# A change to a kernel

A Trainium2 kernel in Tile for eight cores. Each change is traced through the code before it is run; then its result is given, and at the end why.

## The inputs

From the reference program:

~~~python
D_MODEL = 1024
BATCH = 1
SEQ = 512
DEPTH = 1
CHUNK = 64
N_META = 16
QBLK = 128
SB_HEADS = 8
SB_HEAD_DIM = D_MODEL // SB_HEADS
DF_HEADS = 8
DF_HEAD_DIM = D_MODEL // (2 * DF_HEADS)
SB_W = SB_HEADS * SB_HEAD_DIM
DF_QK_W = DF_HEADS * 2 * DF_HEAD_DIM
DF_V_W = DF_HEADS * 2 * DF_HEAD_DIM
IN_W = 3 * SB_W + 2 * DF_QK_W + DF_V_W
D_FF = -(-(8 * D_MODEL) // (3 * 256)) * 256
EPS = 1e-6
kernel_name = 'hybrid_stickbreak_diffattn_block'
_drawn_inputs = setup_float32
def setup_float32(seed: int = 0) -> dict:
    key = jax.random.key(0)
    ks = jax.random.split(key, 20)
    f32 = jnp.float32
    nrm = lambda k, shape, scale: (jax.random.normal(k, shape, f32) * scale)
    gain = lambda k, shape: 1.0 + 0.05 * jax.random.normal(k, shape, f32)
    return {
        'x': jax.random.normal(ks[0], (BATCH, SEQ, D_MODEL), f32),
        'meta': nrm(ks[1], (N_META, D_MODEL), 1.0),
        'norm_mix_g': gain(ks[2], (DEPTH, D_MODEL)),
        'w_in': nrm(ks[3], (DEPTH, D_MODEL, IN_W), D_MODEL ** -0.5),
        'w_gate': nrm(ks[4], (DEPTH, D_MODEL, 2 * D_MODEL), D_MODEL ** -0.5),
        'b_gate': nrm(ks[5], (DEPTH, 2 * D_MODEL), 0.1),
        'lam_q1': nrm(ks[6], (DEPTH, DF_HEAD_DIM), 0.1),
        'lam_k1': nrm(ks[7], (DEPTH, DF_HEAD_DIM), 0.1),
        'lam_q2': nrm(ks[8], (DEPTH, DF_HEAD_DIM), 0.1),
        'lam_k2': nrm(ks[9], (DEPTH, DF_HEAD_DIM), 0.1),
        'subln_g': gain(ks[10], (DEPTH, 2 * DF_HEAD_DIM)),
        'w_br_sb': nrm(ks[11], (DEPTH, SB_W, D_MODEL), SB_W ** -0.5),
        'w_br_df': nrm(ks[12], (DEPTH, DF_V_W, D_MODEL), DF_V_W ** -0.5),
        'w_out': nrm(ks[13], (DEPTH, D_MODEL, D_MODEL), D_MODEL ** -0.5),
        'norm_ffn_g': gain(ks[14], (DEPTH, D_MODEL)),
        'w_ffn_gate': nrm(ks[15], (DEPTH, D_MODEL, D_FF), D_MODEL ** -0.5),
        'w_ffn_up': nrm(ks[16], (DEPTH, D_MODEL, D_FF), D_MODEL ** -0.5),
        'w_ffn_down': nrm(ks[17], (DEPTH, D_FF, D_MODEL), D_FF ** -0.5),
        'norm_final_g': gain(ks[18], (D_MODEL,)),
    }
def setup_float32(seed=0):
    import zlib
    import numpy as np
    out = dict(_drawn_inputs(seed))
    spreads = {}
    factors = {'lam_q1': 172.336, 'lam_k2': 200.0, 'lam_k1': 8.0}
    for name, (base, spread) in spreads.items():
        noise = np.random.default_rng([zlib.crc32(name.encode()), seed]).standard_normal(out[name].shape)
        drawn = base * np.exp(spread * noise) if base else spread * noise
        out[name] = __import__('jax').numpy.asarray(drawn.astype(out[name].dtype))
    for name, factor in factors.items():
        out[name] = (out[name] * factor).astype(out[name].dtype)
    return out
def setup_inputs():
    return {k: jnp.asarray(v).astype(jnp.bfloat16) for k, v in setup_float32(0).items()}
~~~

## The kernel

This version passes the check below. Lines that stand in the diff are not repeated here, as marked.

~~~python
from contextlib import ExitStack
import concourse.bass as bass
from concourse import mybir
from concourse.masks import make_identity
BF = mybir.dt.bfloat16
F32 = mybir.dt.float32
AF = mybir.ActivationFunctionType
ALU = mybir.AluOpType
AX = mybir.AxisListType
ENG = mybir.EngineType
ALL = ("core_a", "core_b", "hbm")
NEG = -1.0e30
EPS = 1e-6
LNEXP = "natural_log_exp_and_others"
def input_shard_spec():
    return {
        "w_gate": (None, None, ALL),
        "b_gate": (None, ALL),
        "w_ffn_gate": (None, None, ALL),
        "w_ffn_up": (None, None, ALL),
        "w_ffn_down": (None, ALL, None),
    }
def kernel(tc, ins, outs):
    nc = tc.nc
    V, S, G, T, Y = nc.vector, nc.scalar, nc.gpsimd, nc.tensor, nc.sync
    pid = nc.partition_id()
    x, meta = ins["x"], ins["meta"]
    HB = [(0, 128), (128, 128), (256, 96)]
# ... lines 29 to 49 stand in the diff
        wv = cp.tile([128, 8, 256], BF, name="wv", tag="u1")
        wgt = cp.tile([128, 8, 256], BF, name="wgt", tag="u2")
        w_in = {n: cp.tile([128, 8, 128], BF, name=f"w_{n}") for n in ("qs", "ks", "qd", "kd")}
        lamv = cp.tile([128, 4, 64], BF, name="lamv")
        def load_in(dst, s):
            Y.dma_start(out=dst, in_=ins["w_in"][0, :, bass.ds(pid * 128 + s * 1024, 128)].rearrange("(k p) c -> p k c", p=128))
        def load_full(name, tagged=None):
            t = cp.tile([128, 8, 1024], BF, name=f"w_{name}")
            for q in range(4):
                Y.dma_start(out=t[:, 2 * q:2 * q + 2, :],
                            in_=ins[name][0, 256 * q:256 * q + 256, :].rearrange("(k p) c -> p k c", p=128))
            return t
        with tc.manual_schedule(engines={ENG.SP}):
            Y.dma_start(out=xt[0][16:128, :], in_=x[0, 0:112, :])
            Y.dma_start(out=xt[0][0:16, :], in_=meta[:, :])
            Y.dma_start(out=vecs[0:8, :], in_=ins["norm_mix_g"][0].rearrange("(k p) -> k p", p=128))
            Y.dma_start(out=xt[1][:], in_=x[0, 112:240, :])
            Y.dma_start(out=xt[2][:], in_=x[0, 240:368, :])
            Y.dma_start(out=xt[3][:], in_=x[0, 368:496, :])
            Y.dma_start(out=xt[4][0:16, :], in_=x[0, 496:512, :])
            load_in(w_in["ks"][:], 1)
            load_in(w_in["qs"][:], 0)
            load_in(w_in["qd"][:], 3)
            load_in(w_in["kd"][:], 4)
            load_in(wv[:, :, 0:128], 2)
            load_in(wv[:, :, 128:256], 5)
            Y.dma_start(out=vecs[8:16, :], in_=ins["norm_ffn_g"][0].rearrange("(k p) -> k p", p=128))
            Y.dma_start(out=vecs[16:18, :], in_=ins["b_gate"][0].rearrange("(k p) -> k p", p=128))
            Y.dma_start(out=vecs[18:19, :], in_=ins["subln_g"][:, :])
            for i, n in enumerate(("lam_q1", "lam_k1", "lam_q2", "lam_k2")):
                Y.dma_start(out=lamv[:, i, :], in_=ins[n][0:1, :].to_broadcast([128, 64]))
# ... lines 81 to 90 stand in the diff
        idb = cp.tile([128, 128], BF, name="idb")
        make_identity(nc, idb[:])
        onesf = cp.tile([128, 128], F32, name="onesf")
        G.memset(onesf[:], 1.0)
        idf = cp.tile([128, 128], F32, name="idf")
        V.tensor_copy(idf[:], idb[:])
        epst = cp.tile([128, 1], F32, name="epst")
# ... lines 98 to 104 stand in the diff
        V.memset(ssq[:], 1.0)
        nones = cp.tile([128, 128], BF, name="nones")
        G.memset(nones[:], -1.0)
        ntri = cp.tile([128, 128], BF, name="ntri")
        G.affine_select(out=ntri[:], in_=nones[:], pattern=[[-1, 128]], compare_op=ALU.is_gt,
                        fill=0.0, base=0, channel_multiplier=1)
        zer = cp.tile([128, 144], BF, name="zer")
        G.memset(zer[:], 0.0)
        cmask = cp.tile([128, 144], BF, name="cmask")
        G.affine_select(out=cmask[:], in_=zer[:], pattern=[[1, 144]], compare_op=ALU.is_gt,
                        fill=NEG, base=0, channel_multiplier=-1)
        vv = cp.tile([128, 5, 256], BF, name="vv")
        G.memset(vv[:, 4, :], 0.0)
        ks = cp.tile([128, 640], BF, name="ks")
        G.memset(ks[:, 528:640], 0.0)
        stab = cp.tile([128, 8], F32, name="stab")
        for h in range(8):
            G.memset(stab[:, h:h + 1], 2.0 ** -(h + 1))
        slope = cp.tile([128, 1], F32, name="slope")
        G.tensor_copy(slope[:], stab[:, bass.ds(pid, 1)])
        qa = [cp.tile([128, 512], BF, name=f"qa{c}") for c in range(2)]
        ka = [cp.tile([128, 528], BF, name=f"ka{c}") for c in range(2)]
        G.memset(ka[0][64:128, :], 0.0)
        G.memset(ka[0][64:65, 256:512], 256.0)
        G.memset(ka[0][64:65, 512:528], 512.0)
        G.iota(ka[0][96:97, 0:512], pattern=[[0, 2], [1, 256]], base=0, channel_multiplier=0, allow_small_or_imprecise_dtypes=True)
        G.iota(ka[0][96:97, 512:528], pattern=[[1, 16]], base=0, channel_multiplier=0, allow_small_or_imprecise_dtypes=True)
        G.tensor_copy(ka[1][64:97, :], ka[0][64:97, :])
        for c in range(2):
            G.tensor_copy(qa[c][64:97, :], slope[64:97, 0:1].to_broadcast([33, 512]))
        dist = cp.tile([128, 128], F32, name="dist")
        G.iota(dist[:], pattern=[[1, 128]], base=0, channel_multiplier=-1, allow_small_or_imprecise_dtypes=True)
        G.tensor_scalar(dist[:], dist[:], 0.0, -2.0, op0=ALU.max, op1=ALU.mult)
        corr = cp.tile([128, 128], BF, name="corr")
        G.tensor_scalar(corr[:], dist[:], slope[:, 0:1], None, op0=ALU.mult)
        G.memset(corr[0:64, 64:128], NEG)
        onesb = cp.tile([128, 128], BF, name="onesb")
        G.memset(onesb[:], 1.0)
        G.memset(hbz[:], 0.0)
        G.memset(zsel[:], 0.0)
        emod = cp.tile([128, 16], F32, name="emod")
# ... lines 146 to 155 stand in the diff
        with tc.collective(
            replica_groups=[list(range(8))],
            shared_outs=[t[:] for t in (r_gate, r_sb, r_df, *r_hn, r_rs, *r_dn, r_y)],
            sems=15,
        ) as cc, tc.manual_schedule(engines={ENG.PE, ENG.Activation}):
            def send(i, out, in_, **kw):
                inc = cc.remote_dma_broadcast_einops(out, in_, remote_sem=cc.sems[i], **kw)
                cc.wait_inc(cc.sems[i], inc, acquire=[out])
            S.preload_act_table_set(LNEXP)
            xg = cp.tile([128, 8, 528], BF, name="xg", tag="u3")
            rstd = cp.tile([128, 5], F32, name="rstd")
            rbc = cp.tile([128, 528], F32, name="rbc")
            vt = cp.tile([128, 32], F32, name="vt")
# ... lines 169 to 177 stand in the diff
            V.tensor_copy(vtm[:], pv[:, 0:8])
            def nrow(i):
                return 128 if i < 4 else 16
            def x_stage(i):
                n = nrow(i)
                pt = bank((128, 8, 128), BF)
                for k in range(8):
                    T.transpose(pt[:, k, 0:n], xt[i][0:n, 128 * k:128 * k + 128], idb[0:n, 0:n])
                V.tensor_tensor(out=xg[:, :, 128 * i:128 * i + n], in0=pt[:, :, 0:n],
                                in1=vtm[:].unsqueeze(2).to_broadcast([128, 8, n]), op=ALU.mult)
                junk = wp.tile([128, 1024], BF, name="junk", tag="junk")
                S.activation(junk[0:n, :], xt[i][0:n, :], AF.Square, scale=1.0 / 32, accum_out=ssq[0:n, i:i + 1])
            def v_stage(i):
                n = nrow(i)
                pvv = bank((128, 256))
                for k in range(8):
                    T.matmul(pvv[0:n, :], lhsT=xg[:, k, 128 * i:128 * i + n], rhs=wv[:, k, :],
                             start=k == 0, stop=k == 7)
                V.tensor_scalar(vv[0:n, i, :], pvv[0:n, :], rstd[0:n, i:i + 1], None, op0=ALU.mult)
            for i in range(5):
                x_stage(i)
            rsqrt(rstd[:], ssq[:], 128)
            dg = cp.tile([128, 5, 128], F32, name="dg", tag="s_dn3")
            V.tensor_tensor(out=dg[:], in0=idf[:].unsqueeze(1).to_broadcast([128, 5, 128]),
                            in1=rstd[:].unsqueeze(2).to_broadcast([128, 5, 128]), op=ALU.mult)
            def proj(w, lo_, n):
                p = bank()
                for k in range(8):
                    T.matmul(p[:, 0:n], lhsT=w[:, k, :], rhs=xg[:, k, lo_:lo_ + n], start=k == 0, stop=k == 7)
# ... lines 207 to 219 stand in the diff
                V.tensor_tensor(out=ks[:, 264 * a:264 * a + 264], in0=pks[a][:, 0:264], in1=rbc[:, 264 * a:264 * a + 264], op=ALU.mult)
            V.scalar_tensor_tensor(out=qs[:], in0=pqs[:], scalar=128.0 ** -0.5, in1=rbc[:, 16:528], op0=ALU.mult, op1=ALU.mult)
            p = proj(w_in["qd"], 16, 512)
            for c in range(2):
# ... lines 224 to 232 stand in the diff
            la = [cp.tile([128, 512], F32, name=f"la{i}", tag=f"y{i}") for i in range(3)]
            aT = [cp.tile([128, 512], BF, name=f"aT{i}") for i in range(3)]
            width = [512, 416, 416]
            def zs(tiles, j, lo_=0):
                b, o = place[j]
                return tiles[b][:, o + lo_:o + 512 - q0[j]]
            for j in (1, 2, 3, 4, 0):
                n = 512 - q0[j]
                T.matmul(zs(zt, j), lhsT=ks[:, 128 * j:128 * j + 128], rhs=qs[:, q0[j]:512], start=j <= 2, stop=False, skip_group_check=True)
                b, o = place[j]
                m0, m = (16, 112) if j == 0 else (0, min(128, n))
                T.matmul(zt[b][:, o:o + m], lhsT=idb[:], rhs=cmask[:, m0:m0 + m], start=False, stop=True, skip_group_check=True)
            for b in (1, 2, 0):
                S.activation(spf[b][:, 0:width[b]], zt[b][:, 0:width[b]], AF.Softplus)
                V.tensor_copy(spb[b][:, 0:width[b]], spf[b][:, 0:width[b]])
            S.preload_act_table_set(LNEXP)
            for a in range(2):
                p = proj(w_in["kd"], 264 * a, 264)
                for c in range(2):
                    V.tensor_tensor(out=ka[c][0:64, 264 * a:264 * a + 264], in0=p[64 * c:64 * c + 64, 0:264],
                                    in1=rbc[64 * c:64 * c + 64, 264 * a:264 * a + 264], op=ALU.mult)
            T.transpose(pv[:], vecs[:], idb[0:32, 0:32])
            V.tensor_copy(vt[:], pv[:])
            gsub = cp.tile([128, 1], F32, name="gsub")
            V.tensor_scalar(gsub[:], vt[:, 18:19], 0.8, None, op0=ALU.mult)
            lsum = cp.tile([128, 2], F32, name="lsum")
            lj = wp.tile([128, 64], F32, name="lj")
            for c in range(2):
                V.scalar_tensor_tensor(out=lj[:], in0=lamv[:, 2 * c, :], scalar=1.0, in1=lamv[:, 2 * c + 1, :],
                                       op0=ALU.mult, op1=ALU.mult, accum_out=lsum[:, c:c + 1])
            lex = cp.tile([128, 2], F32, name="lex")
            S.activation(lex[:], lsum[:], AF.Exp)
            nlam = cp.tile([128, 1], F32, name="nlam")
            V.scalar_tensor_tensor(out=nlam[:], in0=lex[:, 1:2], scalar=-0.2, in1=lex[:, 0:1], op0=ALU.add, op1=ALU.subtract)
            s_df = cp.tile([128, 512], BF, name="s_df")
            st = [{} for _ in range(4)]
            def df_scores(i):
                n = 144 + 128 * i
# ... lines 271 to 287 stand in the diff
                st[i].update(n=n, n1=n1, sc=sc, rem=rem, nmx=nmx)
            def df_exp(i):
                s = st[i]
                n1, nmx, rem, sc = s["n1"], s["nmx"], s["rem"], s["sc"]
# ... lines 292 to 298 stand in the diff
            def df_norm(i):
                den = st[i]["den"]
                if i == 3:
                    V.tensor_tensor(out=den[:, 0:2], in0=den[:, 0:2], in1=den[:, 2:4], op=ALU.add)
                rd = wp.tile([128, 2], F32, name="rd")
                V.reciprocal(rd[:], den[:, 0:2])
                V.tensor_tensor(out=rd[:, 1:2], in0=rd[:, 1:2], in1=nlam[:], op=ALU.mult)
                dgs = wp.tile([128, 2, 128], BF, name="dgs")
                for c in range(2):
                    V.tensor_scalar(dgs[:, c, :], idb[:], rd[:, c:c + 1], None, op0=ALU.mult)
                st[i].update(dgs=dgs)
            def df_trans(i):
                df_norm(i)
                s = st[i]
                pe, dgs = s["pe"], s["dgs"]
                nt = i + 2
                wT = wp.tile([128, 5, 128], BF, name="wT")
                pw = bank((128, 4, 128))
                pw2 = bank((128, 128)) if nt == 5 else None
                for t in range(nt):
                    m = 128 if t < nt - 1 else 16
                    dst = pw[0:m, t, :] if t < 4 else pw2[0:m, :]
                    for c in range(2):
                        T.matmul(dst, lhsT=pe[:, c, 128 * t:128 * t + m], rhs=dgs[:, c, :], start=c == 0, stop=c == 1)
                nf = nt - 1
                V.tensor_copy(wT[:, 0:nf, :], pw[:, 0:nf, :])
                V.tensor_copy(wT[0:16, nf, :], pw[0:16, nf, :] if nf < 4 else pw2[0:16, :])
                s.update(wT=wT, nt=nt)
            def df_out(i):
                s = st[i]
                nt, wT = s["nt"], s["wT"]
                pod = bank((128, 128))
                for t in range(nt):
                    m = 128 if t < nt - 1 else 16
                    T.matmul(pod[:], lhsT=wT[0:m, t, :], rhs=vv[0:m, t, 128:256], start=t == 0, stop=t == nt - 1)
                oss = wp.tile([128, 2], F32, name="oss")
                oj = wp.tile([128, 128], F32, name="oj")
# ... lines 336 to 342 stand in the diff
                T.transpose(pot[:], st[i]["on"][:], idb[:])
                V.tensor_scalar(s_df[:, 128 * i:128 * i + 128], pot[:], gsub[:, 0:1], None, op0=ALU.mult)
            v_stage(0)
            df_scores(3)
            df_exp(3)
            for j in (1, 2, 3, 4, 0):
                for j2 in range(j, 5):
                    T.matmul(zs(zt, j, q0[j2] - q0[j]), lhsT=(ntri if j2 == j else nones)[:], rhs=zs(spb, j2),
                             start=False, stop=j2 == 4, skip_group_check=True)
            for b in (1, 2, 0):
                V.tensor_tensor(out=la[b][:, 0:width[b]], in0=zt[b][:, 0:width[b]], in1=spf[b][:, 0:width[b]], op=ALU.subtract)
                S.activation(aT[b][:, 0:width[b]], la[b][:, 0:width[b]], AF.Exp)
            v_stage(1)
            df_scores(2)
            df_exp(2)
# ... lines 358 to 372 stand in the diff
                if half == 0:
                    pgt[j] = bank()
                for k in range(4 * half, 4 * half + 4):
                    T.matmul(pgt[j][:], lhsT=wgt[:, k, 128 * j:128 * j + 128], rhs=xg[:, k, 16:528], start=k == 0, stop=k == 7, skip_group_check=True)
            def gate_fin(j):
                gt = wp.tile([128, 512], F32, name="gt", tag="gt")
                V.tensor_tensor(out=gt[:], in0=pgt[j][:], in1=rbc[:, 16:528], op=ALU.mult)
                V.tensor_scalar(gt[:], gt[:], bg[:, j:j + 1], -80.0, op0=ALU.add, op1=ALU.max)
                S.activation(gt[:], gt[:], AF.Exp, scale=-1.0)
                S.activation(gt[:], gt[:], AF.Ln, bias=onesf[:, 0:1])
# ... lines 383 to 456 stand in the diff
            with tc.issue_after(cc.last_trigger.ins):
# ... lines 458 to 473 stand in the diff
                    for k in range(4 * half, 4 * half + 4):
                        T.matmul(t[0:m, :], lhsT=w[:, k, o:o + m], rhs=r_hn[half][:, :, k % 4, :], start=k == 0, stop=k == 7, skip_group_check=True)
            for b in range(3):
                ffn(b, 0)
            rcol = cp.tile([128, 4], F32, name="rcol")
            rj = wp.tile([128, 8, 16], F32, name="rj", tag="gt")
            for i in range(4):
                V.scalar_tensor_tensor(out=rj[:], in0=r_rs[:, :, 16 * i:16 * i + 16], scalar=1.0,
                                       in1=idf[:].rearrange("p (r a) -> p r a", a=16), op0=ALU.mult, op1=ALU.mult,
                                       accum_out=rcol[:, i:i + 1])
            for b, (o, m) in enumerate(HB):
                ffn(b, 1)
                tg = wp.tile([128, 512], F32, name="tg", tag="gt")
                sg = wp.tile([128, 512], F32, name="sg", tag="pe", bufs=4)
                V.tensor_tensor(out=tg[0:m, :], in0=acc[b][0][0:m, :], in1=rs[0:m, :], op=ALU.mult)
                S.activation(sg[0:m, :], tg[0:m, :], AF.Silu)
                V.tensor_tensor(out=hid[0:m, b, :].rearrange("p (i r a) -> p r i a", r=8, a=16),
                                in0=acc[b][1][0:m, :].rearrange("p (r i a) -> p r i a", r=8, a=16),
                                in1=sg[0:m, :].rearrange("p (r i a) -> p r i a", r=8, a=16), op=ALU.mult)
            S.preload_act_table_set(LNEXP)
            V.memset(ssf[:], 0.0)
# ... lines 495 to 501 stand in the diff
                        T.matmul(pds[i][h][:], lhsT=hid[0:m, b, 128 * i:128 * i + 128], rhs=wfd[0:m, b, 512 * h:512 * h + 512],
                                 start=b == 0, stop=b == 2, skip_group_check=True)
            def exchange(i):
                s_dn = cp.tile([128, 2, 512], BF, name=f"s_dn{i}", tag=("u1", "u2", "v1", "v2")[i])
# ... lines 506 to 536 stand in the diff
            exchange(0)
            down(1, (2,))
# ... lines 539 to 556 stand in the diff
~~~

## The check

Each version is built for the chip and then run in the instruction-level simulator with its race detector on. The run must end, and the outputs must be finite and agree with the reference within bounds. A version can fail by a data race, a semaphore race, a deadlock, NaN or inf, wrong values, a read of memory that it has not written, or a refusal by the build. The simulator fills memory that was never written with NaN and refuses most reads of bytes that still belong to an earlier tile. Tile gives a tile its slot at its first write; tiles of one tag take their slots in the order in which the code first writes them, while other ready work may be reordered; a deadlock over slots is found when the kernel is built.

## Change 1, to the kernel above

~~~diff
--- before.py
+++ after.py
@@ -29,21 +29,19 @@
     with (
         tc.sbuf_pool(name="const", bufs=1) as cp,
         tc.sbuf_pool(name="work", bufs=2) as wp,
+        tc.psum_pool(name="ps", bufs=4) as pp,
     ):
-        psum = ExitStack()
-        pp = psum.enter_context(tc.psum_pool(name="ps", bufs=4))
-        pp2 = psum.enter_context(tc.psum_pool(name="ps2", bufs=2))
         def bank(shape=(128, 512), dt=F32):
             return pp.tile(list(shape), dt, name="bank", tag="bank")
-        def bank2(shape=(128, 2, 512), dt=F32):
-            return pp2.tile(list(shape), dt, name="bank2", tag="bank2")
+        def bankb(shape=(128, 512), dt=F32):
+            return pp.tile(list(shape), dt, name="bankb", tag="bankb")
         r_gate = cp.tile([128, 2, 8, 64], BF, name="r_gate")
         r_sb = cp.tile([128, 8, 64], BF, name="r_sb")
         r_df = cp.tile([128, 8, 64], BF, name="r_df")
         r_hn = [cp.tile([128, 8, 4, 64], BF, name=f"r_hn{h}") for h in range(2)]
         r_rs = cp.tile([128, 8, 64], F32, name="r_rs")
         r_dn = [cp.tile([128, 2, 512], BF, name=f"r_dn{i}") for i in range(4)]
-        r_y = cp.tile([128, 8, 512], BF, name="r_y")
+        r_y = cp.tile([128, 2, 8, 256], BF, name="r_y")
         xt = [cp.tile([128, 1024], BF, name=f"xt{i}") for i in range(5)]
         vecs = cp.tile([32, 128], BF, name="vecs")
         V.memset(vecs[:], 0.0)
@@ -81,10 +79,12 @@
             Y.dma_start(out=wgt[:], in_=ins["w_gate"][0].rearrange("(k p) c -> p k c", p=128))
             xo = cp.tile([64, 1024], BF, name="xo")
             Y.dma_start(out=xo[:], in_=x[0, bass.ds(pid * 64, 64), :])
-            gfin = cp.tile([32, 512], BF, name="gfin")
-            for h in range(2):
-                Y.dma_start(out=gfin[16 * h:16 * h + 16, :],
-                            in_=ins["norm_final_g"][512 * h:512 * h + 512].unsqueeze(0).to_broadcast([16, 512]))
+            gfin = cp.tile([64, 256], BF, name="gfin")
+            for q in range(2):
+                for h in range(2):
+                    o = 512 * h + 256 * q
+                    Y.dma_start(out=gfin[32 * q + 16 * h:32 * q + 16 * h + 16, :],
+                                in_=ins["norm_final_g"][o:o + 256].unsqueeze(0).to_broadcast([16, 256]))
             wbs = load_full("w_br_sb")
             wbd = load_full("w_br_df")
             wo = load_full("w_out")
@@ -98,7 +98,7 @@
         V.memset(epst[:], EPS)
         zsel = cp.tile([128, 2, 32], BF, name="zsel")
         hbz = cp.tile([128, 2, 4, 4, 32], BF, name="hbz")
-        ssf = cp.tile([32, 4], F32, name="ssf")
+        ssf = cp.tile([64, 4], F32, name="ssf")
         junkb = cp.tile([128, 512], BF, name="junkb")
         V.memset(junkb[:], 0.0)
         ssq = cp.tile([128, 5], F32, name="ssq")
@@ -146,10 +146,11 @@
         G.tensor_copy(emod[:], idf[:, 0:16])
         for r in range(1, 8):
             G.tensor_tensor(out=emod[:], in0=emod[:], in1=idf[:, 16 * r:16 * r + 16], op=ALU.add)
-        pair = cp.tile([32, 2, 16], F32, name="pair")
+        pair = cp.tile([64, 4, 16], F32, name="pair")
         for h in range(2):
             G.tensor_copy(zsel[:, h, 16 * h:16 * h + 16], emod[:])
-            G.tensor_scalar(pair[:, h, :], emod[0:32, :], 2.0 ** -10, None, op0=ALU.mult)
+        for g in range(4):
+            G.tensor_scalar(pair[:, g, :], emod[0:64, :], 2.0 ** -10, None, op0=ALU.mult)
         def rsqrt(out, in_, n):
             S.activation(out, in_, AF.Ln, bias=epst[0:n, 0:1])
             S.activation(out, out, AF.Exp, scale=-0.5)
@@ -169,9 +170,9 @@
             gmix, gffn, bg = vt[:, 0:8], vt[:, 8:16], vt[:, 16:18]
             vtm = cp.tile([128, 8], F32, name="vtm")
             def warm(n):
-                pw_ = bank2()
+                pw_ = bankb()
                 for _ in range(n):
-                    T.matmul(pw_[:, 0, :], lhsT=junkb[:, 0:128], rhs=junkb[:], start=True, stop=True)
+                    T.matmul(pw_[:], lhsT=junkb[:, 0:128], rhs=junkb[:], start=True, stop=True)
             warm(5)
             pv = bank((128, 32), BF)
             T.transpose(pv[:, 0:8], vecs[0:8, :], idb[0:8, 0:8])
@@ -207,13 +208,13 @@
                 return p
             qs = cp.tile([128, 512], BF, name="qs")
             pks = [proj(w_in["ks"], 264 * a, 264) for a in range(2)]
-            pr = bank2()
+            pr = [bankb(), bankb()]
             for i in range(5):
                 n = nrow(i)
-                T.matmul(pr[:, i // 4, 128 * (i % 4):128 * (i % 4) + n], lhsT=onesf[0:n, :], rhs=dg[0:n, i, 0:n], start=True, stop=True,
+                T.matmul(pr[i // 4][:, 128 * (i % 4):128 * (i % 4) + n], lhsT=onesf[0:n, :], rhs=dg[0:n, i, 0:n], start=True, stop=True,
                          skip_group_check=True)
-            S.copy(rbc[:, 0:512], pr[:, 0, :])
-            S.copy(rbc[:, 512:528], pr[:, 1, 0:16])
+            S.copy(rbc[:, 0:512], pr[0][:])
+            S.copy(rbc[:, 512:528], pr[1][:, 0:16])
             S.preload_act_table_set("softplus")
             pqs = proj(w_in["qs"], 16, 512)
             for a in range(2):
@@ -224,9 +225,7 @@
                 V.scalar_tensor_tensor(out=qa[c][0:64, :], in0=p[64 * c:64 * c + 64, :], scalar=0.125,
                                        in1=rbc[64 * c:64 * c + 64, 16:528], op0=ALU.mult, op1=ALU.mult)
             q0 = [0, 112, 240, 368, 496]
-            zt0 = bank()
-            zt12 = bank2()
-            zt = [zt0[:], zt12[:, 0, :], zt12[:, 1, :]]
+            zt = [f()[:] for f in (bank, bankb, bankb)]
             place = [(0, 0), (1, 0), (2, 0), (2, 272), (1, 400)]
             spf = [cp.tile([128, 512], F32, name=f"spf{i}", tag=f"v{i}") for i in range(3)]
             spb = [cp.tile([128, 512], BF, name=f"spb{i}") for i in range(3)]
@@ -271,17 +270,18 @@
                 n1 = min(n, 512)
                 d0 = n - 128
                 dn = n1 - d0
-                sc = bank2()
+                sc = [bankb(), bankb()]
                 rem = bank((128, 2, 16)) if i == 3 else None
                 for c in range(2):
                     ql = qa[c][0:97, 128 * i:128 * i + 128]
-                    T.matmul(sc[:, c, 0:n1], lhsT=ql, rhs=ka[c][0:97, 0:n1], start=True, stop=False, skip_group_check=True)
-                    T.matmul(sc[:, c, d0:n1], lhsT=idb[:], rhs=corr[:, 0:dn], start=False, stop=True, skip_group_check=True)
+                    T.matmul(sc[c][:, 0:n1], lhsT=ql, rhs=ka[c][0:97, 0:n1], start=True, stop=False, skip_group_check=True)
+                    T.matmul(sc[c][:, d0:n1], lhsT=idb[:], rhs=corr[:, 0:dn], start=False, stop=True, skip_group_check=True)
                     if i == 3:
                         T.matmul(rem[:, c, :], lhsT=ql, rhs=ka[c][0:97, 512:528], start=True, stop=False, skip_group_check=True)
                         T.matmul(rem[:, c, :], lhsT=idb[:], rhs=corr[:, dn:128], start=False, stop=True, skip_group_check=True)
                 nmx = wp.tile([128, 4], F32, name="nmx", bufs=4)
-                V.tensor_reduce(out=nmx[:, 0:2], in_=sc[:, :, 0:n1], axis=AX.X, op=ALU.max, negate=True)
+                for c in range(2):
+                    V.tensor_reduce(out=nmx[:, c:c + 1], in_=sc[c][:, 0:n1], axis=AX.X, op=ALU.max, negate=True)
                 if i == 3:
                     V.tensor_reduce(out=nmx[:, 2:4], in_=rem[:], axis=AX.X, op=ALU.max, negate=True)
                     V.tensor_tensor(out=nmx[:, 0:2], in0=nmx[:, 0:2], in1=nmx[:, 2:4], op=ALU.min)
@@ -292,7 +292,7 @@
                 pe = wp.tile([128, 2, 528], BF, name="pe", tag="pe", bufs=4)
                 den = wp.tile([128, 4], F32, name="den", bufs=4)
                 for c in range(2):
-                    S.activation(pe[:, c, 0:n1], sc[:, c, 0:n1], AF.Exp, bias=nmx[:, c:c + 1], accum_out=den[:, c:c + 1])
+                    S.activation(pe[:, c, 0:n1], sc[c][:, 0:n1], AF.Exp, bias=nmx[:, c:c + 1], accum_out=den[:, c:c + 1])
                     if i == 3:
                         S.activation(pe[:, c, 512:528], rem[:, c, :], AF.Exp, bias=nmx[:, c:c + 1], accum_out=den[:, 2 + c:3 + c])
                 s.update(pe=pe, den=den)
@@ -336,7 +336,7 @@
                 S.activation(oj[:], pod[:], AF.Square, scale=128.0 ** -0.5, accum_out=oss[:, 0:1])
                 rsqrt(oss[:, 1:2], oss[:, 0:1], 128)
                 on = wp.tile([128, 128], BF, name="on")
-                V.tensor_scalar(on[:], pod[:], oss[:, 1:2], None, op0=ALU.mult)
+                S.activation(on[:], pod[:], AF.Copy, scale=oss[:, 1:2])
                 s.update(on=on)
             def df_fin(i):
                 pot = bank((128, 128), BF)
@@ -358,15 +358,6 @@
             v_stage(2)
             v_stage(3)
             v_stage(4)
-            df_scores(1)
-            df_exp(1)
-            df_trans(3)
-            po = bank()
-            for j in range(5):
-                T.matmul(po[:, q0[j]:512], lhsT=vv[:, j, 0:128], rhs=zs(aT, j), start=j == 0, stop=j == 4, skip_group_check=True)
-            s_sb = cp.tile([128, 512], BF, name="s_sb")
-            V.tensor_copy(s_sb[:], po[:])
-            send(0, r_sb[:], s_sb[:].rearrange("p (s t) -> p s t", s=8), rearrange="R p S t -> S p R t")
             s_gate = [cp.tile([128, 8, 64], BF, name=f"s_gate{j}") for j in range(2)]
             pgt = {}
             def gate_proj(j, half):
@@ -383,74 +374,86 @@
                 S.activation(s_gate[j][:], gt[:].rearrange("p (s t) -> p s t", s=8), AF.Exp, scale=-1.0)
             def gate_send(j):
                 send((2, 14)[j], r_gate[:, j, :, :], s_gate[j][:], rearrange="R p S t -> S p R t")
+            df_scores(1)
+            df_exp(1)
+            gate_proj(0, 0)
+            gate_proj(0, 1)
+            df_trans(3)
+            po = bank()
+            for j in range(5):
+                T.matmul(po[:, q0[j]:512], lhsT=vv[:, j, 0:128], rhs=zs(aT, j), start=j == 0, stop=j == 4, skip_group_check=True)
+            s_sb = cp.tile([128, 512], BF, name="s_sb")
+            V.tensor_copy(s_sb[:], po[:])
+            send(0, r_sb[:], s_sb[:].rearrange("p (s t) -> p s t", s=8), rearrange="R p S t -> S p R t")
             df_scores(0)
             df_exp(0)
             df_out(3)
             df_trans(2)
-            gate_proj(0, 0)
-            gate_proj(0, 1)
-            df_fin(3)
+            gate_fin(0)
+            gate_send(0)
+            gate_proj(1, 0)
             df_out(2)
             df_trans(1)
-            gate_fin(0)
-            gate_send(0)
+            gate_proj(1, 1)
+            df_fin(3)
+            df_out(1)
             df_trans(0)
-            df_out(1)
+            gate_fin(1)
+            gate_send(1)
             df_fin(2)
-            gate_proj(1, 0)
             df_out(0)
-            gate_proj(1, 1)
             df_fin(1)
-            gate_fin(1)
             def branch(py, w, r, ms):
                 for m in ms:
                     for k in range(8):
                         T.matmul(py[:, m % py.shape[1], :], lhsT=w[:, k, 128 * m:128 * m + 128], rhs=r[:, k, :], start=k == 0, stop=k == 7)
             pys = bank((128, 8, 64))
-            branch(pys, wbs, r_sb, range(4))
+            branch(pys, wbs, r_sb, range(8))
             df_fin(0)
             send(1, r_df[:], s_df[:].rearrange("p (s t) -> p s t", s=8), rearrange="R p S t -> S p R t")
-            gate_send(1)
             with tc.issue_after(cc.last_trigger.ins):
                 wfg = cp.tile([128, 8, 352], BF, name="wfg")
                 G.dma_start(out=wfg[:], in_=ins["w_ffn_gate"][0].rearrange("(k p) c -> p k c", p=128))
                 wfu = cp.tile([128, 8, 352], BF, name="wfu")
                 G.dma_start(out=wfu[:], in_=ins["w_ffn_up"][0].rearrange("(k p) c -> p k c", p=128))
-            branch(pys, wbs, r_sb, range(4, 8))
-            ph = bank((128, 8, 64))
+            dve = ExitStack()
+            dve.enter_context(tc.manual_schedule(engines={ENG.DVE}))
+            ph = [bank((128, 4, 64)) for _ in range(2)]
             for m in range(8):
-                T.matmul(ph[:, m, :], lhsT=xo[:, 128 * m:128 * m + 128], rhs=idb[0:64, 0:64], start=m == 0, stop=False, skip_group_check=True)
+                T.matmul(ph[m // 4][:, m % 4, :], lhsT=xo[:, 128 * m:128 * m + 128], rhs=idb[0:64, 0:64], start=m % 4 == 0, stop=False, skip_group_check=True)
+            warm(3)
             mg0 = cp.tile([128, 8, 64], F32, name="mg0", tag="v0")
             V.tensor_tensor(out=mg0[:].rearrange("p (r j) t -> p r j t", j=2), in0=r_gate[:, :, 0:4, :].rearrange("p j r t -> p r j t"),
                             in1=pys[:].rearrange("p (r j) t -> p r j t", j=2), op=ALU.mult)
             mb = cp.tile([128, 8, 64], BF, name="mb")
             for h in range(2):
                 hs = slice(4 * h, 4 * h + 4)
-                pyd = bank((128, 4, 64))
+                pyd = bankb((128, 4, 64))
                 branch(pyd, wbd, r_df, range(4 * h, 4 * h + 4))
                 mg1 = wp.tile([128, 4, 64], F32, name="mg1")
                 V.tensor_tensor(out=mg1[:].rearrange("p (r j) t -> p r j t", j=2),
                                 in0=r_gate[:, :, 4 + 2 * h:6 + 2 * h, :].rearrange("p j r t -> p r j t"),
                                 in1=pyd[:].rearrange("p (r j) t -> p r j t", j=2), op=ALU.mult)
                 V.tensor_tensor(out=mb[:, hs, :], in0=mg0[:, hs, :], in1=mg1[:], op=ALU.add)
-            for k in range(4):
-                for m in range(8):
-                    T.matmul(ph[:, m, :], lhsT=wo[:, k, 128 * m:128 * m + 128], rhs=mb[:, k, :], start=False, stop=False, skip_group_check=True)
+            def out_proj(ms, ks_):
+                for m in ms:
+                    for k in ks_:
+                        T.matmul(ph[m // 4][:, m % 4, :], lhsT=wo[:, k, 128 * m:128 * m + 128], rhs=mb[:, k, :], start=False, stop=k == 7, skip_group_check=True)
+            out_proj(range(8), range(4))
             s_hn = [cp.tile([128, 4, 64], BF, name=f"s_hn{h}") for h in range(2)]
             hsq = cp.tile([128, 8, 64], BF, name="hsq")
-            pss = bank((128, 64))
+            pss = bankb((128, 64))
             for h in range(2):
                 hs = slice(4 * h, 4 * h + 4)
-                for m in range(4 * h, 4 * h + 4):
-                    for k in range(4, 8):
-                        T.matmul(ph[:, m, :], lhsT=wo[:, k, 128 * m:128 * m + 128], rhs=mb[:, k, :], start=False, stop=k == 7, skip_group_check=True)
-                V.tensor_tensor(out=s_hn[h][:], in0=ph[:, hs, :], in1=gffn[:, hs].unsqueeze(2).to_broadcast([128, 4, 64]), op=ALU.mult)
+                out_proj(range(4 * h, 4 * h + 4), range(4, 8))
+                V.tensor_tensor(out=s_hn[h][:], in0=ph[h][:], in1=gffn[:, hs].unsqueeze(2).to_broadcast([128, 4, 64]), op=ALU.mult)
                 send(3 + h, r_hn[h][:], s_hn[h][:], repeat="R p k t -> S p R k t")
-                S.activation(hsq[:, hs, :], ph[:, hs, :], AF.Square, scale=1.0 / 32)
-            warm(4)
+                S.activation(hsq[:, hs, :], ph[h][:], AF.Square, scale=1.0 / 32)
+            for h in range(2):
+                V.tensor_copy(hbz[:, h, :, :, 16 * h:16 * h + 16], ph[h][:].rearrange("p k (i a) -> p k i a", a=16))
+            warm(2)
             for k in range(8):
                 T.matmul(pss[:], lhsT=onesb[:], rhs=hsq[:, k, :], start=k == 0, stop=k == 7)
-            warm(4)
             hr = cp.tile([128, 64], F32, name="hr")
             rsqrt(hr[:], pss[:], 128)
             send(5, r_rs[:], hr[:], repeat="R p t -> S p R t")
@@ -458,16 +461,20 @@
                 wfd = cp.tile([128, 3, 1024], BF, name="wfd")
                 G.dma_start(out=wfd[:, 0:2, :], in_=ins["w_ffn_down"][0, 0:256, :].rearrange("(k p) c -> p k c", p=128))
                 G.dma_start(out=wfd[0:96, 2, :], in_=ins["w_ffn_down"][0, 256:352, :])
+            S.preload_act_table(AF.Silu)
+            prs = bank()
             for h in range(2):
-                V.tensor_copy(hbz[:, h, :, :, 16 * h:16 * h + 16], ph[:, 4 * h:4 * h + 4, :].rearrange("p k (i a) -> p k i a", a=16))
-            S.preload_act_table(AF.Silu)
-            psum.close()
-            pp = psum.enter_context(tc.psum_pool(name="ps3", bufs=8))
+                for k in range(4):
+                    T.matmul(prs[:, 128 * k:128 * k + 128], lhsT=hbz[:, h, k, :, :].rearrange("p i a -> p (i a)"), rhs=idb[:],
+                             start=h == 0 and k == 0, stop=h == 1, skip_group_check=True)
+            res = cp.tile([128, 512], BF, name="res")
+            V.tensor_copy(res[:], prs[:])
             hid = cp.tile([128, 3, 512], BF, name="hid", tag="u3")
             rs = r_rs[:].rearrange("p r t -> p (r t)")
             acc = []
             for b in range(3):
-                acc.append((bank()[:], bank()[:]))
+                f = bankb if b < 2 else bank
+                acc.append((f()[:], f()[:]))
             def ffn(b, half):
                 o, m = HB[b]
                 for w, t in zip((wfg, wfu), acc[b]):
@@ -495,7 +502,8 @@
             pds = {}
             def down(i, bs):
                 if i not in pds:
-                    pds[i] = (bank(), bank())
+                    f = bank if i == 0 else bankb
+                    pds[i] = (f(), f())
                 for h in range(2):
                     for b in bs:
                         o, m = HB[b]
@@ -506,31 +514,31 @@
                 V.tensor_scalar(s_dn[:, 0, :], pds[i][0][:], rcol[:, i:i + 1], None, op0=ALU.mult)
                 S.activation(s_dn[:, 1, :], pds[i][1][:], AF.Copy, scale=rcol[:, i:i + 1])
                 send(6 + i, r_dn[i][:], s_dn[:], rearrange="R (S a) h f -> S (R a) h f")
-            s_y = cp.tile([128, 512], BF, name="s_y")
-            ov = outs[0][0].rearrange("(r i a) (h f) -> i h a r f", i=4, a=16, h=2)
+            s_y = cp.tile([128, 2, 256], BF, name="s_y")
+            ov = outs[0][0].rearrange("(r i a) (h q f) -> i q h a r f", i=4, a=16, h=2, q=2)
             pf = []
-            def residual(i):
-                pf.append(bank())
-                for h in range(2):
-                    for k in range(4):
-                        T.matmul(pf[i][0:32, 128 * k:128 * k + 128], lhsT=hbz[:, h, k, i, :], rhs=idb[:],
-                                 start=h == 0 and k == 0, stop=False, skip_group_check=True)
             def final_sum(i):
-                p = pf[i][0:32, :]
-                for h in range(2):
-                    T.matmul(p, lhsT=zsel[:, h, :], rhs=r_dn[i][:, h, :], start=False, stop=h == 1, skip_group_check=True)
-                fj = wp.tile([32, 512], BF, name="fj", tag="gt")
-                S.activation(fj[:], p, AF.Square, accum_out=ssf[:, i:i + 1])
+                pf.append(bank((64, 256)))
+                for q in range(2):
+                    p = pf[i][32 * q:32 * q + 32, :]
+                    cs = slice(256 * q, 256 * q + 256)
+                    T.matmul(p, lhsT=idb[:, 32 * i:32 * i + 32], rhs=res[:, cs], start=True, stop=False, skip_group_check=True)
+                    for h in range(2):
+                        T.matmul(p, lhsT=zsel[:, h, :], rhs=r_dn[i][:, h, cs], start=False, stop=h == 1, skip_group_check=True)
+                fj = wp.tile([64, 256], BF, name="fj", tag="gt")
+                S.activation(fj[:], pf[i][:], AF.Square, accum_out=ssf[:, i:i + 1])
             def final_out(i):
-                pr_ = slice(32 * i, 32 * i + 32)
-                pq = bank((32, 1))
-                T.matmul(pq[:], lhsT=pair[:].rearrange("p h a -> p (h a)"), rhs=ssf[:, i:i + 1], start=True, stop=True)
-                rf = wp.tile([32, 1], F32, name="rf")
-                rsqrt(rf[:], pq[:], 32)
-                V.scalar_tensor_tensor(out=s_y[pr_, :], in0=pf[i][0:32, :], scalar=rf[:, 0:1], in1=gfin[:], op0=ALU.mult, op1=ALU.mult)
-                send(10 + i, r_y[pr_, :, :], s_y[pr_, :], repeat="R p f -> S p R f")
-                for h in range(2):
-                    Y.dma_start(out=ov[i, h], in_=r_y[32 * i + 16 * h:32 * i + 16 * h + 16, :, :])
+                pr_ = slice(64 * (i % 2), 64 * (i % 2) + 64)
+                pq = bankb((64, 1))
+                T.matmul(pq[:], lhsT=pair[:].rearrange("p g a -> p (g a)"), rhs=ssf[:, i:i + 1], start=True, stop=True)
+                rf = wp.tile([64, 1], F32, name="rf")
+                rsqrt(rf[:], pq[:], 64)
+                V.scalar_tensor_tensor(out=s_y[pr_, i // 2, :], in0=pf[i][:], scalar=rf[:, 0:1], in1=gfin[:], op0=ALU.mult, op1=ALU.mult)
+                send(10 + i, r_y[pr_, i // 2, :, :], s_y[pr_, i // 2, :], repeat="R p f -> S p R f")
+                for q in range(2):
+                    for h in range(2):
+                        p0 = 64 * (i % 2) + 32 * q + 16 * h
+                        (Y if h == 0 or i < 2 else S).dma_start(out=ov[i, q, h], in_=r_y[p0:p0 + 16, i // 2, :, :])
             down(0, (0, 1))
             down(1, (0, 1))
             down(0, (2,))
@@ -539,18 +547,14 @@
             exchange(1)
             down(2, (0, 1, 2))
             exchange(2)
-            residual(0)
             final_sum(0)
             down(3, (0, 1, 2))
             exchange(3)
-            residual(1)
             final_sum(1)
             final_out(0)
-            residual(2)
             final_sum(2)
             final_out(1)
-            residual(3)
             final_out(2)
             final_sum(3)
             final_out(3)
-            psum.close()
+            dve.close()
~~~

### Trace

1. Inventory, in diff order.
- Pools: `ps` (4) plus `ps2` (2 of two banks) become one `ps` with tags `bank` and `bankb`. `r_y` becomes [128,2,8,256].
- `gfin` becomes [64,256], loaded by four DMAs. `ssf` becomes [64,4], `pair` [64,4,16].
- `warm`, `pr`, `zt` and `sc` move to `bankb`. `on` moves from VectorE to ScalarE.
- Gate projection, `df_*` and `send` are reordered. `ph` becomes two tiles. DVE gets a manual schedule up to `dve.close()`.
- `hbz` copies move earlier. `prs`/`res` replace `residual`. `psum.close()` and `ps3` go.
- `acc`, `pds` and `pf` get new tags. `final_sum`/`final_out` are 64 rows by 256 columns. Some output DMAs issue from `S`.

2. PSUM size. Two tags with `bufs=4` at 2 KiB make 8 banks, 16 KiB, all of PSUM. Before it was 4 + 2·2 = 8. No wider tile remains: `pys` is 8·64·4 = 2048 B, and `pt`, [128,8,128] bf16, is also 2048 B. It fits exactly.

3. Early slots. `bankb`: `warm(5)` takes 1, `pr` 2 and 3, `zt` 4 and then 1 (the warm tile has no reader and frees after its matmuls). `sc` of `df_scores(3)` needs the two `pr` slots, freed by `S.copy(rbc...)`, which stands earlier on ACT. `bank`: `pv`, `pks0`, `pks1` and `pqs` fill four. `p` for `qd` waits for a `ks` multiply, needing `rbc` from `pr`, whose matmuls precede on PE. `zt0` takes the next slot. The two `kd` projections take those of `pqs` and `qd`, both freed by VectorE work that no later PE instruction feeds. No cycle here.

4. Middle slots, where the order changed. Does `po` find a slot? Live are `pgt[0]`, `pw`, `pw2`; `po` is the fourth. `zt0` was freed by `la`, `rem` by `df_exp(3)`, the `pvv` tiles by `vv` writes. `df_out(3)` wants `pod`: `pw` is freed by the `wT` copies, `po` by `s_sb`. `df_trans(2)` follows with `pgt0`, `pod3`, `pw`. Then `gate_fin(0)` frees `pgt0`.
At `df_fin(3)` the live set is at most `pgt1`, `pod2`, `pw` of row 1, and `pot`. `pod3` was freed by the ACT `on` write in `df_out(3)`, ahead of that point on ACT. `df_out(1)` and `df_trans(0)` then reuse slots freed by ACT and VectorE work already queued. Never five whose release stands behind the requester.

5. Work tags with two buffers. `on`: on3, on2, then on1 in `df_out(1)`. Its slot needs on3 read, which `df_fin(3)` does just before `df_out(1)`. on0 in `df_out(0)` needs on2 read, and `df_fin(2)` precedes it. `wT`: row 1 needs row 3's consumed by `df_out(3)`, earlier; row 0 needs `df_out(2)`, earlier. `oss` and `oj` are released inside each `df_out`. That closes the new ACT order.

6. `S.activation(on[:], pod[:], AF.Copy, scale=oss[:, 1:2])`. The Trainium skill's page on ScalarE activation LUTs gives the scale as an immediate or a per-partition pointer. The output is SBUF bf16, so no narrow PSUM write. `oss[:,1:2]` is written by `rsqrt` the line above.

7. `send` order. `send(0)`, `gate_send(0)`, `gate_send(1)`, `send(1)`: indices 0, 2, 14, 1, each still used once; later 3, 4, 5, 6–9, 10–13. `branch(pys, wbs, r_sb, range(8))` makes PE wait for every core's `s_sb` before `df_fin(0)`. Does any core's `send(0)` need a PE instruction behind that branch? It needs `po` and `s_sb`, both earlier, so no cross-core cycle forms.

8. `ph` as two banks. `start=m % 4 == 0` clears once per bank; m = 1..3 find clear bits and overwrite. `out_proj` adds with `start=False`; `k == 7` is last for each m. `pyd` and `pss` sit in other banks. h = 1: `ph[1]` gets m = 4..7, and `gffn[:, hs]` matches. VectorE and ScalarE both read `ph[h]`; Tile serializes two engines on one bank of a tensor.

9. DVE manual order: `mg0`, `mg1`/`mb`, `s_hn`, `hbz`, `res`, `rcol`, `tg`/`hid`, `ssf`, `exchange`, `final_out`. Can an early one wait on a later one? `res` waits for `prs` on PE, which waits for `hbz`, before `res`. PE reaches `prs` after `pss`, which needs `hsq` from ACT, fed by `ph` only. `rcol` waits for `r_rs` from all cores, sent after `rsqrt(hr...)`, needing nothing later on DVE. Acyclic.

10. `prs`/`res`. lhsT `hbz[:, h, k]` is [128, 128], so output row 32i + a32, column 128k + p receives `hbz[p,h,k,i,a32]`. Start only at h = 0, k = 0; k = 1..3 overwrite, h = 1 adds. The other half is zero from `G.memset(hbz...)`, so each sum is one bf16 value and `res` in bf16 loses nothing. All 512 columns are written before the copy.

11. `final_sum(i)`. `idb[:, 32*i:32*i+32]` selects rows 32i..32i+31 of `res`; i = 3 takes 96..127. The output at `pf[i][32*q:...]` is M = 32 at partition 0 or 32, a legal column tile. Does q = 1's start wipe q = 0's sum? The Trainium skill's PSUM page makes the zero region bank × written quadrants, and q = 0 is finished by then anyway. `zsel[:, h, :]` puts the partial sum on rows 16h + a. So row 32q + 16h + a holds columns 512h + 256q + f.

12. Normalization. `gfin` row block 32q + 16h loads `o = 512*h + 256*q`, all 64 rows written. `pair` repeats `emod[0:64]` four times; lhsT is [64,64], so `pq` sums the four rows sharing p mod 16, times 2^-10: the mean over 1024. `ssf` column i has 64 rows. `epst[0:64]` exists.

13. Output. i = 0 writes `s_y[0:64,0]`, i = 1 `[64:128,0]`, i = 2 `[0:64,1]`, i = 3 `[64:128,1]`: disjoint, and `r_y` alike. `p0` for i = 3, q = 1, h = 1 is 112, ending at 128. `ov[i,q,h]` is [16,8,256], equal to `r_y[p0:p0+16, i//2]`. The 16 blocks of `outs` are disjoint.

14. ACT-issued DMAs. In `final_out(2)` the `S` DMA waits for `send(12)` from every core and stands before `final_sum(3)`'s Square. Each core's `send(12)` needs `pf[2]`, `pq` and `s_y`, all earlier, so ACT stalls without a cycle. The DMA is plain SBUF to DRAM, a job the skill's DMA page assigns to SP or ACT.

15. Late slots. `bankb`: w, `pyd0`, `pyd1`, `pss`, then `warm(2)` takes w's slot. `acc[0..1]` take four after `rsqrt` and `mg1`. `pds[1]` and `pds[2]` follow the `hid` writes, `pds[3]` follows `exchange(1)`, and `pq` follows `exchange(2)`, all earlier. `bank`: `prs` beside `ph`; `acc[2]` plus `pds[0]` make four; `pf[0..3]` use four after `exchange(0)`. Closed.

16. SBUF grows about 1024 − 512 + 128 bytes; the total is not formed here.

17. Weighing: no fault was met. The riskiest new access is ACT's read of `r_y` inside the manual order, closed by `cc.wait_inc(cc.sems[i], inc, acquire=[out])` with a producer that needs nothing behind it. Residual risk lies in slot order and space. The forecast is a pass.

Verdict before the run: it passes the check (chance of passing: 79 in 100).

### Result

The version passed the check.

## Why change 1 passed

A near version deadlocked:

~~~text
concourse.bass_interp.DeadlockException: Deadlock detected!
Tile bankb_476 (needed by I-482, InstMatmult from kernel.py::277) is waiting for a slot of tag 'bankb' (without tag= or offset=, a tile's tag is its name) of pool 'ps' (bufs=4); all of that tag's slots are held by bankb_398, bankb_399, bankb_400, bankb_475.
If the tiles on a line above must be live at the same time, raise bufs= for their tag or give some of them another tag.
Core 0, ins I-483, InstMatmult from kernel.py::278 deadlocked waiting for instruction I-482, InstMatmult from kernel.py::277 to start in instruction I-483
[cut]
~~~

From that version to this one:

~~~diff
--- before.py
+++ after.py
@@ -226,5 +226,5 @@
                                        in1=rbc[64 * c:64 * c + 64, 16:528], op0=ALU.mult, op1=ALU.mult)
             q0 = [0, 112, 240, 368, 496]
-            zt = [bankb()[:] for _ in range(3)]
+            zt = [f()[:] for f in (bank, bankb, bankb)]
             place = [(0, 0), (1, 0), (2, 0), (2, 272), (1, 400)]
             spf = [cp.tile([128, 512], F32, name=f"spf{i}", tag=f"v{i}") for i in range(3)]
~~~

The place is `df_scores(3)`: counted from its hunk header, line 277 of the message is `T.matmul(sc[c][:, 0:n1], ...)` and line 278 the `corr` matmul after it. The pool `ps` gives each of the tags `bank` and `bankb` four slots. `zt` is written before that call and read after it: the `ntri`/`nones` matmuls still add to it, and only `la` with `op=ALU.subtract` ends its life.

PE runs in the written order, and `sc = [bankb(), bankb()]` stands between. With `zt = [f()[:] for f in (bank, bankb, bankb)]`, two `bankb` slots are held by `zt` and two remain for `sc`; `pr` has given its own back through `S.copy(rbc...)`. On the `bank` side `zt[0]`, the `pvv` of `v_stage(0)` and `rem` make three.

The near version differs only in `zt = [bankb()[:] for _ in range(3)]`. Three `zt` tiles plus `sc[0]` fill the tag: the three consecutive numbers `bankb_398` to `bankb_400` fit `zt`, `bankb_475` fits `sc[0]`, and `sc[1]`, the `bankb_476` that line 277 needs, has none. I-482 waits for a slot that only matmuls behind it on PE can lead to freeing, so I-483 waits too.

The rule, that a tag's live tiles may not exceed `bufs` while PE's order is fixed, comes from the message and the code. Before the change `zt12` held one two-bank slot of `ps2` and `sc` the other.

The trace in hindsight. Step 3 decided it: it counts `zt` in two `bankb` slots and gives `sc` "the two `pr` slots". It leaves unsaid that `zt` stays live across `df_scores(3)`, which is why the count is exact, and it skips the five `pt` tiles, which are freed earlier. Step 17 ranks another access as riskiest, while the near version broke at the place of step 3. Two steps are wrong in detail, without effect on the verdict. Step 1 moves all of `zt` to `bankb` and gives `acc`, `pds` and `pf` new tags, but `zt[0]`, `acc[2]`, `pds[0]` and `pf` are `bank` tiles, as step 3 and the rest of step 15 count them. Step 15 puts `pss` before `warm(2)`; a slot is given at the first write, and `warm(2)` is written before the first `pss` matmul, which changes nothing because `w` is already free.

Recounted, step 2's 4 + 2·2 = 8 banks, step 7's fifteen indices and step 16's 640 bytes hold. The pass settles step 17's doubts about slot order and space for the build; it settles nothing about the chip.

To carry over. When a change splits a PSUM pool into tags under a fixed PE order, count per tag the tiles live at each new allocation, including those whose last use stands later on PE.
